# A change to a kernel

A Trainium2 kernel in raw Bass. Each change is traced through the code before it is run; then its result is given, and at the end why.

## The inputs

From the reference program:

~~~python
D_MODEL = 1024
BATCH = 1
SEQ = 128
DEPTH = 2
DEC_BATCH = 1
DEC_SEQ = 512
PAST_LEN = 128
GRID_W = 64
N_BRANCH = 4
BRANCH_W = 256
CONV_W = 3
GQA_HEADS = 4
GQA_KV_HEADS = 2
GQA_GROUP = GQA_HEADS // GQA_KV_HEADS
GQA_HEAD_DIM = 64
RET_HEADS = 4
RET_KEY_DIM = 64
RET_VAL_DIM = 64
RET_CHUNK = 128
DIFF_HEADS = 4
DIFF_HEAD_DIM = 32
Q_BLOCK = 128
ROPE_THETA = 10000.0
EPS = 1e-6
GQA_Q_W = GQA_HEADS * GQA_HEAD_DIM
GQA_KV_W = GQA_KV_HEADS * GQA_HEAD_DIM
RET_QK_W = RET_HEADS * RET_KEY_DIM
RET_V_W = RET_HEADS * RET_VAL_DIM
DIFF_QK_W = DIFF_HEADS * 2 * DIFF_HEAD_DIM
DIFF_V_W = DIFF_HEADS * 2 * DIFF_HEAD_DIM
IN_WIDTHS = (
    BRANCH_W, BRANCH_W, BRANCH_W, BRANCH_W,
    GQA_Q_W, GQA_KV_W, GQA_KV_W, BRANCH_W,
    RET_QK_W, RET_QK_W, RET_V_W, BRANCH_W,
    DIFF_QK_W, DIFF_QK_W, DIFF_V_W, BRANCH_W,
)
IN_W = sum(IN_WIDTHS)
kernel_name = "hybrid_prefix_diffusion_step"
~~~

The reference program's inputs, by name, type and shape:

~~~text
x_prompt: float32 [1, 128, 1024]
x_sample: float32 [1, 512, 1024]
cache_gqa_k: float32 [1, 2, 128, 2, 64]
cache_gqa_v: float32 [1, 2, 128, 2, 64]
cache_diff_k: float32 [1, 2, 128, 4, 2, 32]
cache_diff_v: float32 [1, 2, 128, 4, 64]
state_ret: float32 [1, 2, 2, 4, 64, 64]
c: float32 [1, 1024]
c_ctx: float32 [1024]
w_ada: float32 [2, 1024, 3072]
b_ada: float32 [2, 3072]
norm_gain: float32 [2, 1024]
w_in: float32 [2, 1024, 3840]
conv_w: float32 [2, 3, 256]
gqa_q_gain: float32 [2, 64]
gqa_k_gain: float32 [2, 64]
ret_decay: float32 [2, 2, 4]
diff_lambda: float32 [2, 4, 32]
diff_norm_gain: float32 [2, 64]
w_branch: float32 [2, 4, 256, 1024]
w_mgate: float32 [2, 1024, 4096]
w_out: float32 [2, 1024, 1024]
final_gain: float32 [1024]
~~~

## The kernel

This version passes the check below. Parts that the changes do not touch are left out, as marked.

~~~python
import math
from contextlib import ExitStack
import concourse.bass as bass
import concourse.mybir as mybir
from concourse.alu_op_type import AluOpType as ALU
ACT = mybir.ActivationFunctionType
AX = mybir.AxisListType
F32 = mybir.dt.float32
F32R = mybir.dt.float32r
P = 128
DM = 1024
KT = DM // P
DEPTH = 2
NT = 5
TOK = NT * P
HALF = TOK // 2
GRID_W = 64
RAW = 2
EARLY = 6
EARLY_SLOTS = [2, 3, 4, 5, 1]
CW = 256
WARM_ADA, WARM_TURN = 1, 2
WK = KT + 2
EPS = 1e-6
KEYS = 5 * P
CTX_KEYS = 5
O_SCALE = 2.0 ** -30
LAMBDA_INIT = [0.8 - 0.6 * math.exp(-0.3 * l) for l in range(DEPTH)]
A_BG, A_CG, A_IN, A_GATE = 0, 256, 512, 768
B_Q, B_KV, B_GATE = 1024, 1280, 1536
C_Q, C_K, C_V, C_GATE = 1792, 2048, 2304, 2560
D_Q, D_K, D_V, D_GATE = 2816, 3072, 3328, 3584
R_GAIN, R_BADA, R_CONV, R_CTX, R_C, R_END = 0, 16, 64, 76, 84, 92
C_ID, C_ONE, C_RF, C_GF, C_RB, C_GB, C_POS, C_HALF, C_END = 0, 128, 256, 384, 512, 640, 768, 772, 780
ROPE_B, ROPE_D = 4 * 2 * 64, 4 * 2 * 32
class Step:
    def __init__(self, kind, l=0, br="", t=0, h=0, n=0, kt=0, what="", part=0, comps=(), src="", col=0, branch=None,
                 c=0, blk=0, half=0, j=0, pi=0, dest="", b=0, k=0, q=0, of=None):
        self.of = of
        self.kind, self.l, self.br, self.t, self.h, self.n, self.kt = kind, l, br, t, h, n, kt
        self.what, self.part, self.comps, self.src, self.col, self.branch = what, part, comps, src, col, branch
        self.c, self.blk, self.half, self.j, self.pi, self.dest, self.b, self.k, self.q = c, blk, half, j, pi, dest, b, k, q
def spread(main, side):
    out, at = [], 0
    for i, m in enumerate(main):
        out += m
        upto = (i + 1) * len(side) // len(main)
        for s in side[at:upto]:
            out += s
        at = upto
    return out
def staged(rows):
    n = max(g for g, _, _ in rows) + 1
    out = [[] for _ in range(n)]
    for g, _, steps in sorted(rows, key=lambda r: (r[0], r[1])):
        out[g] += steps
    return out
def key_groups(l, br):
    rows = []
    for i, kt in enumerate([0, CTX_KEYS, 1, 2, 3, 4]):
        rows.append((i, 5, [Step("cat", l=l, br=br, what="k", kt=kt)]))
        rows.append((i + 1, 0, [Step("turn", l=l, br=br, what="k", kt=kt)]))
    return staged(rows)
def query_groups(l, br):
# ... lines 65 to 67 left out
    for t in range(NT):
        for h in range(4):
# ... lines 70 to 84 left out
            rows.append((e + 1, 10, [Step("comb", l=l, br=br, t=t, h=h)]))
            e += 2 if br == "B" or t == 0 else 3
            rows.append((e, 2, [Step("pt", l=l, br=br, t=t, h=h)]))
            if h == 3 and (br == "B" or t == 0):
                rows.append((e + 1, 1, [Step("pv", l=l, br=br, t=t, h=h, comps=[0, 1])]))
            elif h % 2 and br == "D" and t > 0:
# ... lines 91 to 93 left out
                rows.append((e + 3, 11, [Step("onorm", l=l, br=br, t=t, part=0)]))
                rows.append((e + 5, 11, [Step("onorm", l=l, br=br, t=t, part=1)]))
                rows.append((e + 7, 3, [Step("yturn", l=l, br=br, t=t)]))
    return staged(rows)
def retention_groups(l):
    rows = []
    for t in range(NT):
        rows.append((2 * t, 5, [Step("kdecay", l=l, t=t)]))
        rows.append((2 * t + 2, 0, [Step("delta", l=l, t=t)]))
    for i in range(3):
        rows.append((2 * NT + 2 + i, 9 * (i > 0), [Step("scan", l=l, part=i)]))
    g = 2 * NT
    for t in range(NT):
        rows.append((g, 6, [Step("qdecay", l=l, t=t)]))
        rows.append((g + 2, 3, [Step("rturn", l=l, t=t)]))
        rows.append((g + 4, 2, [Step("rscore", l=l, t=t)]))
        rows.append((g + 6, 1, [Step("rout", l=l, t=t)]))
        rows.append((g + 9, 0, [Step("oturn", l=l, br="C", t=t)]))
        rows.append((g + 9, 7, [Step("onorm", l=l, br="C", t=t, part=0)]))
        rows.append((g + 10, 8, [Step("onorm", l=l, br="C", t=t, part=1)]))
        rows.append((g + 12, 4, [Step("yturn", l=l, br="C", t=t)]))
        g += 4
    return staged(rows)
def make_plan():
    plan = []
    n_chunk = [0]
    def chunk(l, src, col, branch=None):
        c = Step("load", l=l, n=n_chunk[0], src=src, col=col, branch=branch)
        n_chunk[0] += 1
        return c
    def pieces(c):
        return [Step("split", l=c.l, n=c.n, part=i, of=c) for i in range(4 if c.branch is None else 5)]
    order = [0, 4, 1, 5, 2, 6, 3, 7]
    early = [Step("asplit", l=0, c=c, q=1) for c in order]
    later = [(l, g, kh) for l, g in ((0, 4), (0, 5), (1, 0), (1, 1), (1, 2), (1, 3), (1, 4), (1, 5)) for kh in range(2)]
    for l in range(DEPTH):
        phases = []
        def ysplits(br):
            return [Step("ysplit", l=l, br=br, half=h) for h in range(2)]
        def tok(src, col, dest):
            c = chunk(l, src, col)
            return c, [[Step("ztok", l=l, n=c.n, t=t, dest=dest)] for t in range(NT)]
        def wide(src, ca, cb, lone):
            if src == "w_out" and n_chunk[0] % 2:
                ca, cb = cb, ca
            (a, name_a), (b, name_b) = ca, cb
            a, b = chunk(l, src, a), chunk(l, src, b)
            kind = "out" if src == "w_out" else "ztok"
            names = [name_a, name_b] if a.n % 2 == 0 else [name_b, name_a]
            one = lambda c, name: [Step(kind, l=l, n=c.n, t=lone, dest=name, q=c.col // CW if kind == "out" else 0)]
            two = [[Step(kind, l=l, n=a.n, j=b.n, pi=1, t=t, dest=name_a, what=names, q=min(a.col, b.col) // CW if kind == "out" else 0)]
                   for t in range(NT) if t != lone]
            out = []
            for k, u in enumerate([one(a, name_a)] + two + [one(b, name_b)]):
                c = {0: a, NT: b}.get(k)
                out += [[("chunk", c, 1, 0.5)] * (c is not None) + [Step("pass", l=l, n=u[0].n, q=0, of=u[0])], [Step("pass", l=l, n=u[0].n, q=1, of=u[0])], u]
            return out
        def feat(col, dest):
            c = chunk(l, "w_in", col)
            return c, [[Step("zfeat", l=l, n=c.n, blk=b, half=h, dest=dest)] for b in range(2) for h in range(2)]
        def gates(i, pi, q):
            c = chunk(l, "w_mgate", i * DM + q * CW, branch=i)
            return c, [[Step("gate", l=l, n=c.n, blk=b, half=h),
                        Step("branch", l=l, n=c.n, blk=b, half=h, j=2 * q + b, pi=pi)]
                       for b in range(2) for h in range(2)]
        p1 = wide("w_in", (D_K, "dk"), (D_Q, "dq"), 0) if l else [tok("w_in", D_K, "dk"), tok("w_in", D_Q, "dq")]
        pa = [feat(A_CG, "cg"), feat(A_IN, "in")]
        p2 = [tok("w_in", D_V, "dv"), feat(D_GATE, "gate"), feat(A_GATE, "agate"), feat(A_BG, "bg")]
        p3 = [gates(0, 0, q) for q in range(4)]
        p4 = wide("w_in", (B_KV, "bkv"), (B_Q, "bq"), 4)
        p4b = [feat(B_GATE, "gate")]
        p5 = [gates(3, 1, q) for q in range(4)]
        p6 = wide("w_in", (C_K, "ck"), (C_Q, "cq"), 0)
        p6b = [tok("w_in", C_V, "cv"), feat(C_GATE, "gate")]
        p7 = [gates(1, 2, q) for q in range(4)]
        p8 = [gates(2, 3, q) for q in range(4)]
        p9 = wide("w_out", (0, ""), (CW, ""), 0) + wide("w_out", (2 * CW, ""), (3 * CW, ""), 4)
        def units(ch):
            out = []
            for c, us in ch:
                for k, u in enumerate(us):
                    out += [[("chunk", c, 2, 1)] * (k == 0) + [Step("pass", l=l, n=c.n, q=0, of=u[0])], [Step("pass", l=l, n=c.n, q=1, of=u[0])], u]
            return out
        def pair(two):
            (ck, _), (cq, _) = two
            k, q = units(two[:1]), units(two[1:])
            k[0][0], q[0] = ("chunk", ck, 1, 1), q[0][1:]
            q[9] = [("chunk", cq, 1, 1)] + q[9]
            kt, qt = ([sum(x[3 * t:3 * t + 3], []) for t in range(NT)] for x in (k, q))
            out = [kt[0]]
            for t in range(NT - 1):
                out += [kt[t + 1], qt[t]]
            return out + [qt[NT - 1]]
        body = []
        flat = lambda groups: [s for g in groups for s in g]
        if l == 0:
            def quarter(j):
                return [Step("adat", l=0, c=order[2 * j + 1]), *[Step("warm", part=WARM_TURN - (j < 3))] * (j > 1), Step("scales", l=0, part=j), Step("hquarter", l=0, part=j)]
            for i, c in enumerate(order):
                body += [early[i]]
                body += [Step("hstat", l=0, t=i - 1)] * (i in (1, 2)) + [Step("xscale", l=0, t=i - 2)] * (i in (2, 3))
                body += [Step("hturn", l=0, t=0)] * (i == 3)
                if i % 2:
                    body += [Step("adat", l=0, c=order[i - 1])]
                elif i:
                    body += quarter(i // 2 - 1)
                body += [Step("hearly", l=0, t=1)] * (i == 4)
                body += [Step("ada", l=0, c=c, of=early[i])] + [Step("warm", part=WARM_ADA)] * (i in (5, 6))
            first = pieces(p1[0][0])
            for piece in first:
                piece.k = 1
            body += [p1[0][0]] + [Step("xfirst", l=0, t=2)] + first[:2] + quarter(3) + first[2:]
            second = Step("hturn", l=0, t=1, part=1)
            body += [Step("lowpart", of=piece) for piece in first[:2]] + [second] + [Step("lowpart", of=piece) for piece in first[2:]]
            body += [Step("hround", l=0, t=1, of=second), Step("hstat", l=0, t=2), Step("xscale", l=0, t=2)]
        if l == 0:
            for i, unit in enumerate(pair(p1)):
                body += unit + [Step("xfirst", l=0, t=t) for t in (3, 4)] * (i == 0)
                if i in (1, 3, 5):
                    t = 2 + i // 2
                    body += [Step("hturn", l=l, t=t)] + [Step("hstat", l=l, t=t + 1), Step("xscale", l=l, t=t + 1)] * (t + 1 < NT)
        else:
            plan[plan.index("next")] = ("chunk", p1[0][0][1], 0, 0, "now")
            p1[0] = p1[0][1:]
            for i in range(NT + 1):
                body += flat(p1[3 * i:3 * i + 3])
                if i < 3:
                    body += [Step("xscale", l=l, t=4)] * (i == 1) + [Step("hturn", l=l, t=2 + i)]
        body += [Step("decays", part=0)] * (l == 0)
        u = units(pa)
        for t in range(1, NT):
            u[2 * t - 1] = u[2 * t - 1] + [Step("vec", l=l, br="D", t=t, part=1)]
        if l == 0:
            u[4] = u[4] + [Step("decays", part=1)]
            for i in range(4 * DEPTH):
                u[8 + 2 * i] = u[8 + 2 * i] + [Step("mask", l=i // 4, h=i % 4)]
        body += flat(u[:3]) + spread(u[3:], key_groups(l, "D"))
        m = units(p2) + units(p3)
        bg = 15 + 2 * 12
        for i in range(6):
            m[1 + 2 * i] = m[1 + 2 * i] + [Step("conv", l=l, b=i // 3, part=i % 3)]
        for b in range(2):
            m[bg + 2 + 2 * b] = m[bg + 2 + 2 * b] + [Step("conv", l=l, b=b, part=3)]
        m[bg + 11] = m[bg + 11] + [Step("convend", l=l, b=b, half=h) for h in range(2) for b in range(2)] + ysplits("A")
        body += spread(m, query_groups(l, "D"))
        p4[0] = p4[0] + ysplits("D")
        for t in range(NT + 1):
            body += flat(p4[3 * t:3 * t + 3])
            body += [Step("vec", l=l, br="B", t=i, part=p) for i, p in (((t - 2, 1), (t - 1, 0)) if t < NT - 1 else ((2, 1), (3, 0)) if t == NT else ()) if i >= 0]
        m = units(p4b) + units(p5)
        m[0] = [("chunk", p4b[0][0], 1, 1)] + m[0][1:]
        for i, t, part in ((0, NT - 2, 1), (1, NT - 1, 0), (5, NT - 1, 1)):
            m[i] = m[i] + [Step("vec", l=l, br="B", t=t, part=part)]
        body += flat(m[:12]) + spread(m[12:], key_groups(l, "B") + query_groups(l, "B"))
        u = p6 + units(p6b)
        u[0] = u[0] + ysplits("B")
        body += flat(u[:33])
        body += spread(u[33:] + units(p7), retention_groups(l))
        u = units(p8)
        u[0] = ysplits("C") + [Step("gate_out", l=l)] + u[0]
        for t in range(NT):
            u[2 + 7 * t] = u[2 + 7 * t] + [Step("xload", l=l, t=t)]
        for c in range(2):
            u[36 + 4 * c] = u[36 + 4 * c] + [Step("gate_in", l=l, c=c)]
        for t in range(2):
            u[45 + t] = u[45 + t] + [Step("msplit", l=l, t=t)]
        body += flat(u)
        u = p9
        outs = [u[3 * i + 2][0] for i in range(2 * NT + 2)]
        for i, s in enumerate(outs):
            at = 3 * (i + (i <= NT + 1)) + 2
            u[at] = u[at] + [Step("square", l=l, t=s.t, q=s.q, of=s)]
        for t in (2, 3, 4):
            u[3 * (t - 2) + 2] = u[3 * (t - 2) + 2] + [Step("msplit", l=l, t=t)]
        if l + 1 < DEPTH:
            ahead, u[33] = u[33][0], u[33][1:]
            u[32] = [u[32][0], ("chunk", ahead[1], 0, 0, "now")] + u[32][1:]
            early = Step("hturn", l=1, t=1, part=1)
            u[35] = [u[35][0], Step("hround", l=1, t=1, of=early), "next"] + u[35][1:]
        u, last = flat(u[:21]), u[21:]
        body += u
        for t in range(NT):
            turned = l + 1 < DEPTH and t >= 2
            body += [Step("xscale", l=l + 1, t=0)] * (turned and t == 2)
            body += flat(last[3 * t:3 * t + 3])
            body += [Step("xscale", l=l + 1, t=t - 1)] * turned + [Step("hturn", l=l + 1, t=0)] * (turned and t == 2) + [early] * (turned and t == 3)
            if l + 1 < DEPTH:
                body += [Step("scales", l=l + 1)] * (t == 0) + [Step("hstat", l=l + 1, t=t)]
                body += [Step("xout", l=l, t=t)]
            else:
                body += [Step("ynorm", l=l, t=t - 1, part=0)] * (t > 0)
                body += [Step("ynorm", l=l, t=t - 1, part=1)] * (0 < t < NT - 1) + [Step("ystat", l=l, t=t)]
                body += [Step("ynorm", l=l, t=i, part=p) for i, p in ((t - 1, 1), (t, 0), (t, 1))] * (t == NT - 1)
        plan += body
    chunks = [e[1] for e in plan if isinstance(e, tuple)]
    nxt = {c.n: d for c, d in zip(chunks, chunks[1:])}
    out, due, passes = [], [], 0
    for e in plan:
        if isinstance(e, tuple):
            _, c, delay, gap, *now = e
            host = (c.src == "w_in" and c.col in (B_GATE, C_V, C_GATE)) or c.branch in (1, 2) or \
                (c.src == "w_out" and c.col == CW)
            if later and host:
                l, a, kh = later.pop(0)
                load = Step("asplit", l=l, c=a, half=kh)
                due.append((passes + delay + 1, load))
                due += [(passes + 7 + 1 * i, Step("adav", l=l, c=a, half=kh, part=i, of=load)) for i in range(4)]
                due += [(passes + 13 + i, Step("adas", l=l, c=a, half=i)) for i in range(2 * kh)]
            if c.n in nxt:
                if now:
                    group = pieces(nxt[c.n])
                    for piece in group:
                        piece.k = 1
                    out += [nxt[c.n]] + group + [Step("lowpart", of=piece) for piece in group]
                    continue
                due.append((passes + delay, nxt[c.n]))
                for i, piece in enumerate(pieces(nxt[c.n])):
                    piece.k = 1
                    at = passes + delay + int(gap * i)
                    due += [(at, piece), (at + 1 * (delay > 1), Step("lowpart", of=piece))]
            continue
        out.append(e)
        if e.kind == "pass":
            passes += 1
            out += [s for at, s in due if at == passes]
            due = [(at, s) for at, s in due if at > passes]
    assert not later and not due
    return number(out)
def number(plan):
    n = dict.fromkeys(("big", "big_act", "out", "bk", "tg", "tp", "hturn", "to", "sc", "maps", "exps", "rscore",
                       "adat", "adav", "adas", "pieces", "raw", "pow", "es", "head", "comb", "cat", "hstat", "ysplit", "msplit", "mod",
                       "square", "qturn", "kdecay", "qdecay", "ada", "asplit", "vec", "bkd"), 0)
    raw_total = [0] * EARLY
    chunk_used, first_piece = {}, {}
    pieces_of, es_turn, head_to, qslot_sc, last_big = {}, {}, {}, {}, {}
    raws, comb_of, v_tiles, z_tiles = {}, {}, {}, {}
    for s in plan:
        k = s.kind
        s.before = dict(n)
        if k in ("load", "asplit"):
            s.slot = EARLY_SLOTS[n["asplit"] % 5] if s.q == 1 else n["raw"] % RAW
            s.last = raws.get(s.slot)
            raws[s.slot] = s
            raw_total[s.slot] += 0 if k == "load" and s.n == 0 else 32 if k == "load" and s.branch is not None else 16
            s.raw_target = raw_total[s.slot]
            n["raw"] += s.q != 1
            if k == "asplit":
                s.a = n["asplit"]
                n["asplit"] += 1
        if k == "split":
            s.rows = (2 * s.part, 2 * s.part + 2)
            s.used = chunk_used.get(s.n - 2)
            n["pieces"] += 1
            s.of.last_piece = s.piece = n["pieces"]
            if s.part == 0:
                first_piece[s.n] = n["pieces"] - 1
            pieces_of[s.n] = n["pieces"]
        if k == "adav":
            n["adav"] += 2
            s.of.last_use = n["adav"]
        if k == "adas":
            n["adas"] += 1
            s.sc_exp, s.sc_sm = n["exps"], n["rscore"]
        if k == "ada":
            s.a = n["ada"]
            n["ada"] += 1
            assert s.of.a == s.a
        if k in ("ztok", "zfeat", "gate", "out"):
            s.big = n["big"]
            s.bank = s.big % 2
            s.pieces = pieces_of[s.n]
            new = s.j if s.pi and k in ("ztok", "out") else s.n
            s.pieces = pieces_of[new]
            s.first = s.n not in chunk_used
            s.piece0 = first_piece[new] if new not in chunk_used else None
            s.bank_free = last_big.get(s.bank)
            n["big"] += 1
            chunk_used[s.n] = (n["big"], chunk_used.get(s.n, (0, 0))[1])
            if s.pi and k in ("ztok", "out"):
                chunk_used[s.j] = (n["big"], 0)
            if k == "out":
                n["out"] += 1
                last_big[s.bank] = ("out", n["out"])
            else:
                n["big_act"] += 1
                for dest in s.what if k == "ztok" and s.pi else [s.dest]:
                    if k == "ztok" and dest in ("dk", "dq", "bkv", "bq"):
                        z_tiles[(s.l, "D" if dest[0] == "d" else "B", s.t)] = n["big_act"]
                if k == "ztok" and s.dest in ("dv", "bkv"):
                    v_tiles[(s.l, "D" if s.dest == "dv" else "B", s.t)] = n["big_act"]
                last_big[s.bank] = ("act", n["big_act"])
        if k in ("branch", "ada"):
            s.bk_evac, s.bk_tg = n["bkd"], n["mod"]
            if k == "branch":
                s.bk = n["bk"]
                s.pieces = pieces_of[s.n]
                n["bk"] += 1
                chunk_used[s.n] = (chunk_used[s.n][0], n["bk"])
            if k == "branch" and s.pi == 0:
                n["mod"] = n["tg"]
            else:
                n["bkd"] += 1
        if k == "gate" or (k == "zfeat" and s.dest in ("gate", "agate")):
            s.tg = n["tg"]
            n["tg"] += 1
        if k == "branch":
            s.tg = n["tg"] - 1
            if s.pi == 0:
                n["mod"] = n["tg"]
        if k in ("turn", "pt", "hturn", "rturn") and not (k == "turn" and s.br == "B" and s.what == "q"):
            s.tp = n["tp"]
            s.tp_h = n["hturn"]
            n["tp"] += 1
        if k == "hturn":
            s.of = s
            n["hturn"] += 1
        if k in ("pv", "oturn", "yturn", "delta", "rout", "adat") or (k == "turn" and s.br == "B" and s.what == "q"):
            s.to = n["to"]
            n["to"] += 1
        if k in ("map", "rscore"):
            s.sc = n["sc"]
            s.sc_exp, s.sc_sm = n["exps"], n["rscore"]
            n["sc"] += 1
            if k == "map":
                s.map = n["maps"]
                n["maps"] += 1
                s.exp = n["exps"]
                n["exps"] += len(s.comps)
                s.es = n["es"]
                n["es"] += len(s.comps)
                s.e_at = [(s.es + c) % (4 if s.br == "D" else 2) for c in range(len(s.comps))]
                assert all(at in es_turn for at in s.e_at) or s.l == 0 and s.br == "D" and s.t == 0
                s.e_free = [es_turn.pop(at, 0) for at in s.e_at]
            else:
                n["rscore"] += 1
        if k in ("comb", "pt", "pv"):
            mine = [m for m in plan if m.kind == "map" and (m.l, m.br, m.t, m.h) == (s.l, s.br, s.t, s.h)]
            s.es = mine[0].es
            s.e_at = sum([m.e_at for m in mine], [])
            s.exps = mine[-1].exp + len(mine[-1].comps)
        if k == "comb":
            n["comb"] += 1
            comb_of[(s.l, s.br, s.t, s.h)] = n["comb"]
        if k == "pt":
            s.head = n["head"]
            n["head"] += 1
            s.combs = comb_of[(s.l, s.br, s.t, s.h)]
            for at in s.e_at:
                es_turn[at] = n["tp"]
            s.p_slot = 0 if s.t == 0 else s.h % 2 if s.br == "D" else s.h
            s.p_at = P * s.h if s.t == 0 else 0
            s.pt_free = head_to.get(s.p_slot, 0)
        if k == "pv":
            s.turns = {m.h: m for m in plan if m.kind == "pt" and (m.l, m.br, m.t) == (s.l, s.br, s.t) and m.h // 2 in s.comps}
            s.tp_need = s.turns[s.h].tp + 1
            for m in s.turns.values():
                head_to[m.p_slot] = n["to"]
            s.v_need = max(v_tiles[(s.l, s.br, t)] for t in ([0] if s.t == 0 else range(1, NT)))
        if k == "cat":
            s.cat = n["cat"]
            s.cat_free, s.cat_free_to = n["tp"], n["to"]
            n["cat"] += 1
        if k == "turn":
            s.cat = n["cat"]
            if s.what == "q":
                s.qs = n["qturn"]
                n["qturn"] += 1
                s.q_free = qslot_sc.get(s.qs - 2, 0)
        if k == "map":
            q = [m for m in plan if m.kind == "turn" and m.what == "q" and (m.l, m.br, m.t) == (s.l, s.br, s.t)
                 and m.part == (s.h // 2 if s.br == "D" else 0)][0]
            s.qs, s.q_need = q.qs, (q.to if s.br == "B" else q.tp) + 1
            qslot_sc[s.qs] = n["sc"]
            s.k_need = max(k.tp + 1 for k in plan if k.kind == "turn" and k.what == "k" and (k.l, k.br) == (s.l, s.br))
        if k in ("hstat", "onorm", "ystat", "vec"):
            if k in ("hstat", "ystat") or (k in ("onorm", "vec") and s.part == 0):
                n["pow"] += 1
            s.pow = n["pow"]
            if k == "vec":
                s.z_need = z_tiles[(s.l, s.br, s.t)]
            if k in ("hstat", "vec"):
                n[k] += 1
        if k in ("ysplit", "adat"):
            n[k] += 1
        if k in ("msplit", "kdecay", "qdecay", "square"):
            n[k] += 1
    o_last, fm_last = {}, 0
    outs = {(s.l, s.t): s.big + 1 for s in plan if s.kind == "out"}
    for s in plan:
        if s.kind == "square":
            s.of.squared = s.before["square"]
    pows, turned = {}, {}
    for s in plan:
        if s.kind == "split" and s.n >= 2:
            assert s.used == chunk_used[s.n - 2], s.n
        if s.kind == "yturn":
            o_last[s.t % 2] = s.to + 1
        if s.kind == "oturn":
            s.o_free = o_last.get(s.t % 2, 0)
        if s.kind == "oturn":
            fm_last = s.to + 1
# ... lines 495 to 507 left out
def build(nc, t_in, t_out, x_mid, gate_rows):
    plan = make_plan()
    ctx = ExitStack()
    with ctx:
        def sb(name, shape, dt=F32):
            return ctx.enter_context(nc.sbuf_tensor(name, shape, dt))
        def bank(name, cols=512):
            return ctx.enter_context(nc.psum_tensor(name, [P, cols], F32))
        def sem(name):
            return ctx.enter_context(nc.semaphore(name))
        h_hi = sb("h_hi", [P, KT, TOK], F32R)
        h_lo = sb("h_lo", [P, KT, TOK], F32R)
        w_raw = sb("w_raw", [P, RAW, WK, CW])
        w_hi = sb("w_hi", [P, 2, WK, CW], F32R)
        w_lo = sb("w_lo", [P, 2, WK, CW], F32R)
        merged = sb("merged", [P, KT, TOK])
        za = sb("za", [P, NT, 512])
        zv = sb("zv", [P, NT + 1, 256])
        k_at = nc.sbuf_base
        k_stack = sb("k_stack", [P, 8, 6 * P], F32R)
        ada_sum = nc.alloc_sbuf_tensor_at("ada_sum", [P, 2, 512], F32, offset=k_at + 4 * 6 * P * 4)
        early_raw = nc.alloc_sbuf_tensor_at("early_raw", [P, 3, KT, CW], F32, offset=k_at)
        q_stack = sb("q_stack", [P, 2, 4, P], F32R)
        work = sb("work", [P, 4 * TOK + 2 * TOK + 1024])
# ... lines 532 to 536 left out
        rb = sb("rb", [P, 512])
        ada_rows = sb("ada_rows", [P, CW])
        o_s = sb("o_s", [P, 2, 256])
        cst = sb("cst", [P, 256])
# ... lines 541 to 566 left out
        E, PT, CAT = 0, 4 * TOK, 6 * TOK
# ... lines 568 to 571 left out
        gate_bc = work[:, PT:PT + 2048].rearrange("p (c n) -> p c n", c=2)
        final_gain = merged[:, 0:2, :].rearrange("p a b -> p (a b)")[:, 0:DM]
        mflat = merged[:, :, :].rearrange("p a b -> p (a b)")
        x_scaled = lambda l, t: mflat[:, (t % 2) * DM:(t % 2 + 1) * DM] if l else x_res[t]
        def raw_slot(i):
            return w_raw[:, i, 0:KT, :] if i < RAW else early_raw[:, i - RAW, :, :] if i < 5 else mflat[:, 0:KT * CW].rearrange("p (k n) -> p k n", k=KT)
        def ada_half(s):
            return raw_slot(s.slot).rearrange("p (a b) n -> p a (b n)", b=2)
        def raw_rows(s):
            a, b = s.rows
            return raw_slot(s.of.slot)[:, a:b, :] if b <= KT else w_raw[:, s.of.slot, a:b, :]
        hf = [mflat[:, 2 * DM:3 * DM], mflat[:, 3 * DM:4 * DM]]
        squares = mflat[:, 4 * DM:5 * DM]
        cond = cond_w[:, 0:2 * KT].rearrange("p (k c) -> p k c", c=2)
        o_fm = rb[:, 256:512]
# ... lines 587 to 597 left out
        G = [bank("G0"), bank("G1")]
        BK = bank("BK")
        S = bank("S", 1024)
        TP = bank("TP", 1024)
        TO = bank("TO")
# ... lines 603 to 647 left out
        def raw_chunk(s):
            w = t_in["w_ada" if s.kind == "asplit" else s.src][s.l]
            col = s.c * CW if s.kind == "asplit" else s.col
            return w[:, col:col + CW].rearrange("(k p) c -> p k c", p=P)
        block = ctx.enter_context(nc.Block())
        @block.sync
        def _(sp):
# ... lines 655 to 661 left out
            for s in plan:
                if s.kind in ("load", "asplit"):
# ... lines 664 to 677 left out
                    sp.dma_start(raw_slot(s.slot), raw_chunk(s)).then_inc(raw_in[s.slot], 16)
                    if s.kind == "load" and s.branch is not None:
                        q = (s.col % DM)
                        sp.dma_start(w_raw[:, s.slot, KT:WK, :],
                                     t_in["w_branch"][s.l, s.branch][:, q:q + CW].rearrange("(k p) c -> p k c", p=P)
                                     ).then_inc(raw_in[s.slot], 16)
                if s.kind == "xfirst":
# ... lines 685 to 701 left out
        def _(pool):
# ... lines 703 to 777 left out
            pool.wait_ge(cache_out, 16 * 6 * DEPTH)
        def kv_view(br, what, src):
            if br == "D":
                c = catb.rearrange("p (m a b d) -> p m a b d", m=8, a=2, b=2)
                if what == "k":
                    x = src.rearrange("p (m d) -> p m d", m=8).unsqueeze(2).broadcast_to([P, 8, 2, 32])
                    return x, c[:, :, 0, :, :], c[:, :, 1, :, :]
                c = catb[:, 0:512].rearrange("p (m a b d) -> p m a b d", m=4, a=2, b=2)
                x = src.rearrange("p (m d) -> p m d", m=4).unsqueeze(2).broadcast_to([P, 4, 2, 32])
                return x, c[:, :, :, 0, :], c[:, :, :, 1, :]
            if what == "k":
                c = catb[:, 0:512].rearrange("p (g w r d) -> p g w r d", g=2, w=2, r=2)
                x = src[:, 0:P].rearrange("p (g d) -> p g d", g=2).unsqueeze(2).broadcast_to([P, 2, 2, 64])
                return x, c[:, :, 0, :, :], c[:, :, 1, :, :]
            c = catb[:, 0:512].rearrange("p (h w d) -> p h w d", h=4, w=2)
            return src.rearrange("p (h d) -> p h d", h=4), c[:, :, 0, :], c[:, :, 1, :]
        def cat_source(s):
            if s.what == "k":
                return kc[:, :] if s.kt == 0 else za[:, 0 if s.kt == CTX_KEYS else s.kt, 256:512]
            return za[:, s.t, 128 * s.part:128 * s.part + 128] if s.br == "D" else za[:, s.t, 0:256]
        def cat_tile(s):
            return s.t if s.what == "q" else 0 if s.kt == CTX_KEYS else s.kt
        def e_slot(i):
            return work[:, E + i * TOK:E + (i + 1) * TOK]
        def p_slot(m):
            at = (PT, PT + TOK, E + 2 * TOK, E + 3 * TOK)[m.p_slot] + m.p_at
            return work[:, at:at + (P if m.t == 0 else TOK)]
        def y_source(br):
            return merged[:, 2:4, :] if br == "A" else gy[:, :, :]
        A_SLOT = {"bg": 0, "cg": 2, "in": 4, "agate": 6}
        @block.scalar
        def _(act):
            steps = [0]
            def after(ins):
                steps[0] += 1
                ins.then_inc(act_step, 1)
                act.wait_ge(act_step, steps[0])
            act.wait_ge(cols_ready, 1)
            nc.scalar.activation(tanh_c, cols[:, R_CTX:R_END], ACT.Tanh, scale=0.5).then_inc(tanh_done, 1)
            for s in plan:
# ... lines 818 to 853 left out
                elif k == "square":
                    act.wait_ge(x_added, s.of.before["out"] + 1)
                    act.wait_ge(yl_done, s.before["ysplit"])
                    act.wait_ge(sq_done, NT + s.before["square"])
                    width = CW * (1 + s.of.pi)
                    nc.scalar.activation(gflat[:, 0:width], x_res[s.t][:, s.q * CW:s.q * CW + width], ACT.Square,
                                         accum_out=qsum[:, s.t, s.q:s.q + 1]).then_inc(sq_done, 1)
                elif k == "hquarter":
# ... lines 862 to 874 left out
                elif k == "hturn" and (s.l, s.t) != (0, 0):
# ... lines 876 to 887 left out
                    ins.then_inc(tp_evac, 1)
                if k == "hround" or k == "hturn" and (s.l, s.t) != (0, 0) and s.part == 0:
                    done = s.l * NT + s.t
                    act.wait_ge(tp_evac, s.of.tp + 1)
# ... lines 892 to 896 left out
                if k in ("ztok", "zfeat", "gate"):
# ... lines 898 to 908 left out
                    if k == "zfeat" and s.dest == "gate":
                        act.wait_ge(yl_done, s.before["ysplit"])
                    if k == "gate" or s.dest in ("gate", "agate"):
                        if s.tg >= 2:
                            act.wait_ge(tg_used, s.tg - 1)
                    act.wait_ge(big_done, s.big + 1)
                    if k == "ztok":
                        t = s.t
                        dests = s.what if s.pi else [s.dest]
                        for i, dest in enumerate(dests):
                            z = g[:, CW * i:CW * i + CW]
                            if dest == "bkv":
                                nc.scalar.activation(za[:, t, 256:384], z[:, 0:P], ACT.Copy)
# ... lines 922 to 965 left out
                elif k == "map":
# ... lines 967 to 971 left out
                    for i, c in enumerate(s.comps):
                        if s.e_free[i]:
                            act.wait_ge(tp_done, s.e_free[i])
                        col = (s.es + i) % 8
                        if s.t == 0:
                            src, dst = S[:, 512 * i:512 * i + P], e_slot(s.e_at[i])[:, 0:P]
                        else:
                            src = S[:, :].rearrange("p (a n) -> p a n", a=2)[:, :, 0:HALF]
                            dst = e_slot(s.e_at[i]).rearrange("p (a n) -> p a n", a=2)
                        nc.scalar.activation(dst, src, ACT.Exp, bias=neg_max[:, col:col + 1],
                                             accum_out=e_sum[:, col:col + 1]).then_inc(exp_done, 1)
                elif k == "pt":
                    n = P if s.t == 0 else TOK
# ... lines 985 to 1006 left out
        def _(dve):
            steps = [0]
            def after(*ins):
                for i in ins:
                    i.then_inc(dve_step, 1)
                steps[0] += len(ins)
                dve.wait_ge(dve_step, steps[0])
            V = nc.vector
            def ask_rstd(s, src, m, width, scratch, eps=EPS):
                after(V.tensor_tensor(scratch, src, src, ALU.mult))
                dve.wait_ge(pow_done, s.pow - 1)
                after(V.tensor_reduce(msq[:, 0:m], scratch, AX.X, ALU.add))
                V.tensor_scalar(st[:, 0:m], msq[:, 0:m], 1.0 / width, eps, ALU.mult, ALU.add).then_inc(pow_ask, 1)
# ... lines 1020 to 1031 left out
            for s in plan:
# ... lines 1033 to 1062 left out
                if k == "ada":
                    dve.wait_ge(ada_used, s.a + 1)
                    dve.wait_ge(to_done, s.before["to"])
                    V.tensor_copy(ada_rows[:, :], BK[:, 0:CW]).then_inc(bk_evac, 1)
                elif k == "adat":
                    dve.wait_ge(to_done, s.to + 1)
# ... lines 1069 to 1102 left out
                elif k == "hstat":
# ... lines 1104 to 1106 left out
                    else:
                        dve.wait_ge(sq_done, NT + s.before["square"])
                        after(V.tensor_reduce(ssum[:, s.t:s.t + 1], qsum[:, s.t, :], AX.X, ALU.add))
                    V.tensor_scalar(st[:, s.t:s.t + 1], ssum[:, s.t:s.t + 1], 1.0 / DM, EPS, ALU.mult, ALU.add).then_inc(pow_ask, 1)
                elif k == "xscale":
                    dve.wait_ge(pow_done, s.pow)
# ... lines 1113 to 1133 left out
                elif k == "hturn" and (s.l, s.t) != (0, 0):
# ... lines 1135 to 1145 left out
                    ins.then_inc(h_half, 1)
                if k == "hround" or k == "hturn" and (s.l, s.t) != (0, 0) and s.part == 0:
                    done = s.l * NT + s.t
                    dve.wait_ge(hh_done, done + 1)
                    V.tensor_tensor(h_lo[:, :, s.t * P:(s.t + 1) * P], hf[s.t % 2].rearrange("p (k n) -> p k n", k=KT),
                                    h_hi[:, :, s.t * P:(s.t + 1) * P].bitcast(F32), ALU.subtract).then_inc(hl_done, 1)
                if k == "zfeat" and s.dest in ("gate", "agate"):
# ... lines 1153 to 1155 left out
                    V.scalar_tensor_tensor(out=dst, in0=tg[:, s.tg % 2, :], scalar=1.0, in1=dst, op0=ALU.add,
                                           op1=ALU.mult).then_inc(tg_used, 1)
                elif k == "branch":
                    half = slice(s.half * HALF, (s.half + 1) * HALF)
                    dve.wait_ge(bk_done, s.bk + 1)
# ... lines 1161 to 1231 left out
                elif k == "map":
                    dve.wait_ge(sc_done, s.sc + 1)
                    col, n = s.es % 8, len(s.comps)
                    if s.t == 0:
                        V.tensor_reduce(neg_max[:, col:col + n], S[:, :].rearrange("p (a n) -> p a n", a=2)[:, 0:n, 0:P], AX.X, ALU.max,
                                        negate=True).then_inc(max_ready, 1)
                    else:
                        V.tensor_reduce(neg_max[:, col:col + 1], S[:, :].rearrange("p (a n) -> p a n", a=2)[:, :, 0:HALF], AX.XY, ALU.max,
                                        negate=True).then_inc(max_ready, 1)
                elif k == "comb":
                    col, n = s.es % 8, P if s.t == 0 else TOK
                    inv = e_inv[:, s.t % 2, s.h, :]
                    dve.wait_ge(exp_done, s.exps)
                    if s.br == "B":
                        after(V.reciprocal(inv[:, 0:1], e_sum[:, col:col + 1]))
                        V.tensor_scalar(e_slot(s.e_at[0])[:, 0:n], e_slot(s.e_at[0])[:, 0:n], inv[:, 0:1], None, ALU.mult).then_inc(comb_done, 1)
                        continue
                    r = ratio[:, s.h:s.h + 1]
                    after(V.reciprocal(inv, e_sum[:, col:col + 2]))
                    after(V.scalar_tensor_tensor(out=r, in0=e_sum[:, col:col + 1], scalar=inv[:, 1:2],
                                                 in1=neg_lam[:, s.l:s.l + 1], op0=ALU.mult, op1=ALU.mult))
                    V.scalar_tensor_tensor(out=e_slot(s.e_at[0])[:, 0:n], in0=e_slot(s.e_at[1])[:, 0:n], scalar=r, in1=e_slot(s.e_at[0])[:, 0:n],
# ... lines 1254 to 1301 left out
                elif k == "delta":
                    dve.wait_ge(tp_done, s.before["tp"])
                    dve.wait_ge(to_done, s.to + 1)
                    src = TO[:, 0:256].rearrange("p (h n) -> p h n", h=4)
                    if s.t == 0:
                        V.tensor_copy(ctx_state, src).then_inc(to_evac, 1)
                    else:
                        c = s.t - 1
                        todo = ([(0, 64, c + 1)] if c < 3 else []) + ([(64, 128, c - 1)] if c > 0 else [])
                        for a, b, to in todo:
                            ins = V.tensor_copy(states[a:b, to, :, :], src[a:b, :, :])
                        ins.then_inc(to_evac, 1)
                elif k == "scan":
# ... lines 1315 to 1343 left out
                elif k == "out":
# ... lines 1345 to 1347 left out
                    if s.before["out"] >= 2:
                        dve.wait_ge(x_added, s.before["out"] - 1)
                    width = CW * (1 + s.pi)
                    half = slice(s.q * CW, s.q * CW + width)
                    tmp = (ra, rb)[s.big % 2][:, 0:width]
                    V.tensor_tensor(tmp, G[s.bank][:, 0:width], gate_bc[:, 0 if s.t == 0 else 1, half], ALU.mult).then_inc(out_evac, 1)
                    dve.wait_ge(out_evac, s.before["out"] + 1)
                    V.tensor_tensor(x_res[s.t][:, half], x_res[s.t][:, half], tmp, ALU.add).then_inc(x_added, 1)
                elif k == "ystat":
                    dve.wait_ge(pow_done, s.pow - 1)
                    dve.wait_ge(sq_done, NT + s.before["square"])
                    after(V.tensor_reduce(ssum[:, s.t:s.t + 1], qsum[:, s.t, :], AX.X, ALU.add))
                    V.tensor_scalar(st[:, s.t:s.t + 1], ssum[:, s.t:s.t + 1], 1.0 / DM, EPS, ALU.mult, ALU.add).then_inc(pow_ask, 1)
                elif k == "ynorm":
                    dve.wait_ge(pow_done, s.pow)
# ... lines 1363 to 1367 left out
        def _(pe):
            mm = nc.tensor.matmul
            def tp_free(s):
                if s.tp:
                    pe.wait_ge(tp_evac, s.tp)
                if s.tp_h:
                    pe.wait_ge(h_half, s.tp_h)
# ... lines 1375 to 1377 left out
            for s in plan:
                k = s.kind
                if k in ("pass", "ztok", "zfeat", "gate", "out"):
# ... lines 1381 to 1390 left out
                    else:
                        pe.wait_ge(hl_done, NT * (s.l + 1))
                    pe.wait_ge(hi_done, s.pieces if s.piece0 is None or i else s.piece0 + 1)
                    w = s.n % 2
                    token = s.kind in ("ztok", "out")
# ... lines 1396 to 1406 left out
                    for kt in range(KT):
# ... lines 1408 to 1412 left out
                        elif token:
                            ins = mm(g[:, 0:CW], a[:, kt, t], b[:, w, kt, :], start=first, stop=last)
                        else:
                            ins = mm(g[:, 0:HALF], a[:, w, kt, c], b[:, kt, half], start=first, stop=last)
                    if i == 2:
                        ins.then_inc(big_done, 1)
                if k == "branch":
                    if s.bk_evac:
                        pe.wait_ge(bk_evac, s.bk_evac)
# ... lines 1422 to 1432 left out
                if k == "warm":
                    for _ in range(s.part):
                        mm(G[1][:, 0:CW], ident, cst[:, :], start=True, stop=True)
                if k == "ada":
                    if s.bk_evac:
# ... lines 1438 to 1442 left out
                    for kt in range(KT):
                        r = 32 * (kt % 4)
                        ins = mm(BK[r:r + 32, 0:CW], cond_w[:, 2 * kt:2 * kt + 32], raw[:, kt, :], start=kt < 4, stop=kt >= 4, tile_position=(0, r))
                    ins.then_inc(ada_used, 1)
                elif k == "adat":
# ... lines 1448 to 1550 left out
                elif k == "rturn":
                    tp_free(s)
                    pe.wait_ge(qdec_done, NT * s.l + s.t + 1)
                    for i in range(8):
                        src = catb[:, i * P:(i + 1) * P] if i < 4 else za[:, s.t, (i - 4) * P:(i - 3) * P]
                        ins = nc.tensor.transpose(TP[:, i * P:(i + 1) * P], src, ident)
                    ins.then_inc(tp_done, 1)
                elif k == "rscore":
# ... lines 1559 to 1585 left out
INS = ["x_prompt", "x_sample", "cache_gqa_k", "cache_gqa_v", "cache_diff_k", "cache_diff_v", "state_ret", "c", "c_ctx",
       "w_ada", "b_ada", "norm_gain", "w_in", "conv_w", "gqa_q_gain", "gqa_k_gain", "ret_decay", "diff_lambda",
       "diff_norm_gain", "w_branch", "w_mgate", "w_out", "final_gain"]
OUTS = [("y_prompt", (1, P, DM)), ("y_sample", (1, 4 * P, DM)), ("gqa_k", (1, DEPTH, P, 2, 64)), ("gqa_v", (1, DEPTH, P, 2, 64)),
# ... lines 1590 to 1610 left out
def kernel(**inputs):
# ... lines 1612 to 1617 left out
    t_in = {n: nc.dram_tensor("in_" + n, a.shape, F32, kind="ExternalInput").ap() for n, a in arrays.items()}
    t_out = {n: nc.dram_tensor("out_" + n, shape, F32, kind="ExternalOutput").ap() for n, shape in OUTS}
    x_mid = nc.dram_tensor("x_mid", (NT * P, DM), F32, kind="Internal").ap()
    gate_rows = nc.dram_tensor("gate_rows", (DEPTH, 2, DM), F32, kind="Internal").ap()
# ... lines 1622 to 1625 left out
~~~

## The check

Each version is built for the chip and then run in the instruction-level simulator with its race detector on. The run must end, and the outputs must be finite and agree with the reference within bounds. A version can fail by a data race, a semaphore race, a deadlock, NaN or inf, wrong values, a read of memory that it has not written, or a refusal by the build. The simulator fills memory that was never written with NaN and refuses most reads of bytes that still belong to an earlier tile.

## Change 1, to the kernel above

~~~diff
--- before.py
+++ after.py
@@ -291,7 +291,7 @@
     for e in plan:
         if isinstance(e, tuple):
             _, c, delay, gap, *now = e
-            host = (c.src == "w_in" and c.col in (B_GATE, C_V, C_GATE)) or c.branch in (1, 2) or \
+            host = (c.src == "w_in" and c.col in (C_V, C_GATE)) or (c.branch == 3 and c.col % DM == CW) or c.branch in (1, 2) or \
                 (c.src == "w_out" and c.col == CW)
             if later and host:
                 l, a, kh = later.pop(0)
~~~

### Trace

1. The single hunk alters `host` in `make_plan`. Chunk `("w_in", B_GATE)` stops being a host. The chunk with `c.branch == 3 and c.col % DM == CW` becomes one. It decides after which pass an `asplit` load, four `adav` and possibly `adas` steps are emitted. Touched: the slots of `w_raw`, `raw_in`, `ada_sum`, and through them the plan counters.

2. Which chunk is meant? `gates(i, pi, q)` uses `col = i * DM + q * CW`. For i=3, q=1 that is 3328, and 3328 % 1024 = 256 = `CW`. For q=0, 2, 3 the remainders are 0, 512, 768. Exactly one chunk per layer matches. With `branch` None the comparison is False, so a `w_in` column of remainder 256 is not caught.

3. Does `assert not later and not due` hold? Before, hosts per layer were B_GATE, C_V, C_GATE, four of branch 1, four of branch 2 and one `w_out`: 12. After: 12 as well. `later` holds 8 pairs times 2 = 16. Layer 0 takes 12, through (1,3,1); layer 1 takes 4. The assert closes.

4. Which pieces move? Plan order is p4b, p5, p6, p6b. The first pop of a layer moves from p4b to p5's q=1; the second pop is still at C_V. So only (0,4,kh=0) and (1,4,kh=0) move. `range(2*kh)` is empty for kh=0, so no `adas` moves. The (0,5,1) pop stays at branch 1 q0, so `gate_out` of layer 0 meets the same `adas` steps before it. Layer 1's pop of (1,5,1) also stays.

5. Timing by hand, with passes = X at the q=1 tuple. `units` gives delay 2, gap 1. Load of q2: X+2. `asplit`: X+3. Pieces of q2: X+2 to X+6, low parts X+3 to X+7. `adav`: X+7 to X+10. A gate chunk has four units of two passes, 8 passes, so q3 loads at X+10 and C_K at X+18.

6. Is a raw slot taken too soon? Loads alternate by `n["raw"] % RAW`: q2 in slot r, A in 1-r, q3 in r, C_K in 1-r. A follows q1's chunk, whose low parts end by X-8+7 = X-1. q3 follows q2, low parts by X+7, load at X+10. C_K follows A, last `adav` at X+10, load at X+18. `s.last`, `raw_target`, `last_piece` and `last_use` are recomputed in `number`. The sync waits themselves are left out. The same sequence, gate chunk then A then gate chunk, is what branch 1 and 2 hosts make.

7. Does the parity shift matter for q0, q1? They now sit in the opposite slots. `raw_rows` indexes `s.of.slot`, and the branch rows go to `w_raw[:, s.slot, KT:WK, :]`, which both slots possess (`WK` = 10). `raw_total` adds 32 per branch load and 16 per A, per slot. After A the old parity returns.

8. Does `ada_sum` collide with B attention, now running during `adav`? Its offset is 4*6*128*4 = 12288 bytes and it is 2*512*4 = 4096 bytes long, so it lies in `k_stack` rows 4 and 5. For B, `kv_view` fills `catb[:, 0:512]` for keys, four blocks of 128, hence four rows of `k_stack`, bytes 0 to 12287. D fills eight, but its queries are spread over p2 and p3, before p4; the later `adav` is further from those reads. No overlap with B's keys follows from these shapes.

9. Is the partial sum intact until (0,4,1)? From q=1 come 8+8+8 passes to the end of p5, then 12 in p6, then C_V, whose `adav` start 7 later. The first half ends at X+10, so the order kh=0, kh=1 is kept. D keys of the next layer come later still.

10. Can the move close a cycle? Every step remains in one plan read by all engines in order; A waits on earlier steps, `adav` on A, C_K on `adav`. All edges printed point backwards. `assert s.used == chunk_used[s.n - 2]` concerns pieces, whose positions against passes do not change.

11. Does `adav` use scratch that B query steps use, such as `work` or `rb`? The `adav` bodies are left out. Old positions X'+7 to X'+10 from B_GATE already reached p5's start, where B keys begin; other hosts run under retention. Mid-query overlap is new and cannot be settled from printed lines.

12. Forecast: counts, slots and sums agree. The riskiest access is `adav` writing `ada_sum` while B maps read `k_stack`; the 12288-byte offset closes it. A remaining possible fault is a race on unseen scratch. A pass is expected.

Verdict before the run: it passes the check (chance of passing: 82 in 100).

### Result

The version passed the check.

## Why change 1 passed

A near version read memory that it had not written, or went out of bounds:

~~~text
RuntimeError: Attempt to read data for sbuf tensor k_stack (id: 14) accessed memory that's potentially conflicting with
  - ada_sum_49 (line 528, 
~~~

From that version to this one:

~~~diff
--- before.py
+++ after.py
@@ -292,5 +292,5 @@
         if isinstance(e, tuple):
             _, c, delay, gap, *now = e
-            host = (c.src == "w_in" and c.col in (A_BG, C_V, C_GATE)) or c.branch in (1, 2) or \
+            host = (c.src == "w_in" and c.col in (C_V, C_GATE)) or (c.branch == 3 and c.col % DM == CW) or c.branch in (1, 2) or \
                 (c.src == "w_out" and c.col == CW)
             if later and host:
~~~

The riskiest point is where the first half's `adav` steps fall relative to reads of `k_stack`. `ada_sum` lies over it: `offset=k_at + 4 * 6 * P * 4` is 12288 bytes, so its 4096 bytes cover block 4 and 1024 bytes of block 5 (3072 bytes per block).

D keys use all eight blocks (`"p (m a b d) -> p m a b d", m=8, a=2, b=2`). B keys fill only `catb[:, 0:512]`, four blocks ending at byte 12288.

The near version hosted the load on `A_BG`, the last chunk of `p2`. Its `adav` steps then came 7 to 10 passes later, at the end of that chunk and the start of `p3`, while `spread(m, query_groups(l, "D"))` was still running. A D step, likely `map`, then read `k_stack` over bytes taken by `ada_sum`, which is what the message reports.

The new condition `(c.branch == 3 and c.col % DM == CW)` picks `p5`'s q=1, after all D queries and under B attention, whose blocks stop below `ada_sum`. The deciding rule comes from the code's offsets and the message. The `adav` and `map` matmul bodies are left out.

On a chip. No chip run of this version is shown, and a pass in the simulator leaves that open.

The trace in hindsight. Step 8 decided it: blocks 4 and 5 belong to D, and B stops at byte 12288. Step 7 is false: "q0, q1. They now sit in the opposite slots". `B_GATE` loaded q0 at delay 1 and the `asplit` at delay 2, and q1's tuple loads q2 at X+2 and the `asplit` at X+3, so q1 and q2 change slots; the conclusion is unaffected, since both slots have `WK` rows. Step 6 left the sync waits unseen and step 11 the `adav` scratch; the passing run settles both doubts for the simulator only. Step 11 is also wrong that "other hosts run under retention": `retention_groups` is spread over `u[33:] + units(p7)`, so this holds for C_GATE and for branch 1 except the last two `adav` of its q=3, which fall in p8, while the `adav` of C_V fall within its own ten passes before it and those of branch 2 and `w_out` come after it.

To carry over. When a step that writes an aliased buffer is rescheduled, compute which blocks of the host tensor the alias covers and check that every phase now overlapping it uses only the other blocks.
